# A change to a kernel

A Trainium2 kernel in Tile for eight cores. Each change is traced through the code before it is run; then its result is given, and at the end why.

## The inputs

From the reference program:

~~~python
D_MODEL = 1024
BATCH = 1
SEQ = 256
DEPTH = 2
CHUNK = 64
Q_BLOCK = 128
HEAD_DIM = 64
N_HEADS_DIFF = 4
N_HEADS_SB = 4
N_HEADS_FOX = 4
DIFF_VDIM = 2 * HEAD_DIM
WIDTH_DIFF = N_HEADS_DIFF * DIFF_VDIM
WIDTH_SB = N_HEADS_SB * HEAD_DIM
WIDTH_FOX = N_HEADS_FOX * HEAD_DIM
N_BRANCH = 3
ROPE_THETA = 10000.0
N_EXPERTS = 8
TOP_K = 2
D_FF = 3584
ALPHA = (2 * DEPTH) ** 0.25
BETA = (8 * DEPTH) ** -0.25
N_DENSE = (DEPTH + 1) // 2
N_MOE = DEPTH // 2
SPLIT_SIZES = (
    N_HEADS_DIFF * 2 * HEAD_DIM,
    N_HEADS_DIFF * 2 * HEAD_DIM,
    WIDTH_DIFF,
    WIDTH_SB, WIDTH_SB, WIDTH_SB,
    WIDTH_FOX, WIDTH_FOX, WIDTH_FOX,
    N_HEADS_FOX,
    N_BRANCH * D_MODEL,
)
N_IN = sum(SPLIT_SIZES)
kernel_name = "hybrid_diff_stickbreak_fox_moe_deepnorm"
~~~

The reference program's inputs, by name, type and shape, before any split over the cores:

~~~text
x: bfloat16 [1, 256, 1024]
ln_in_g: bfloat16 [1024]
ln_in_b: bfloat16 [1024]
w_in: bfloat16 [2, 1024, 6148]
b_forget: bfloat16 [2, 4]
lam_q1: bfloat16 [2, 64]
lam_k1: bfloat16 [2, 64]
lam_q2: bfloat16 [2, 64]
lam_k2: bfloat16 [2, 64]
diff_norm_g: bfloat16 [2, 128]
w_up_diff: bfloat16 [2, 512, 1024]
w_up_sb: bfloat16 [2, 256, 1024]
w_up_fox: bfloat16 [2, 256, 1024]
w_out: bfloat16 [2, 1024, 1024]
ln_mix_g: bfloat16 [2, 1024]
ln_mix_b: bfloat16 [2, 1024]
ln_ffn_g: bfloat16 [2, 1024]
ln_ffn_b: bfloat16 [2, 1024]
w_gate_dense: bfloat16 [1, 1024, 3584]
w_up_dense: bfloat16 [1, 1024, 3584]
w_down_dense: bfloat16 [1, 3584, 1024]
w_router: bfloat16 [1, 1024, 8]
b_router: bfloat16 [1, 8]
w_gate_moe: bfloat16 [1, 8, 1024, 3584]
w_up_moe: bfloat16 [1, 8, 1024, 3584]
w_down_moe: bfloat16 [1, 8, 3584, 1024]
~~~

## The kernel

This version passes the check below.

~~~python
import math
import numpy as np
import concourse.bass as bass
from concourse import mybir
S = 256
D = 1024
DFF = 3584
FFC = DFF // 8
NIN = 6148
ALPHA = 4.0 ** 0.25
AF = mybir.ActivationFunctionType
AL = mybir.AluOpType
AX = mybir.AxisListType
GROUPS = [list(range(8))]
ALL = ("core_a", "core_b", "hbm")
def input_shard_spec():
    return {
        "w_up_diff": (None, None, ALL),
        "w_up_sb": (None, None, ALL),
        "w_up_fox": (None, None, ALL),
        "w_out": (None, ALL, None),
        "w_gate_dense": (None, None, ALL),
        "w_up_dense": (None, None, ALL),
        "w_down_dense": (None, ALL, None),
        "w_gate_moe": (None, ALL, None, None),
        "w_up_moe": (None, ALL, None, None),
        "w_down_moe": (None, ALL, None, None),
    }
def _tables():
    import ml_dtypes
    inv = 10000.0 ** (-np.arange(32, dtype=np.float32) / 32)
    ang = np.arange(S, dtype=np.float32)[:, None] * inv[None, :]
    p = np.arange(128)
    cos = np.cos(ang)[:, p % 32].T
    sin = np.sin(ang)[:, p % 32].T * np.where(p % 64 < 32, -1.0, 1.0)[:, None]
    cf = np.zeros((2, 128, 644), np.float32)
    cf[0, :, 0:256] = cos
    cf[0, :, 256:512] = sin[p ^ 32]
    cf[1, :, 0:256] = 1.0
    cf[0, :, 512:640] = 1.0
    cf[1, :, 576:640] = 1.0
    cf[0, :, 640:644] = [1.0, 0.0, -0.5, 0.0]
    cf[1, :, 640:644] = [0.0, 1.0, 0.0, 0.0]
    neg = -1e30
    cb = np.zeros((2, 128, 384), np.float32)
    k = np.arange(128)
    cb[0, :, 0:128] = np.where(k[None] // 64 <= k[:, None] // 64, 0, neg)
    cb[1, :, 0:128] = np.where(k[None] <= k[:, None], 0, neg)
    cb[:, :, 128:256] = np.where(k[:, None] < k[None], 0, neg)
    cb[:, p, 256 + (p ^ 32)] = 1.0
    eye = np.eye(128, dtype=np.float32)
    j = np.arange(128)
    cg = np.zeros((128, 384), np.float32)
    cg[:, 0:128] = -(j[:, None] >= j[None, :]).astype(np.float32)
    cg[:, 128:256] = -(j[:, None] <= j[None, :]).astype(np.float32)
    cg[:, 256:384] = -1.0
    es = np.zeros((8, 128, 8), np.float32)
    for c in range(8):
        es[c, :, c] = 1.0
    tb = np.zeros((128, 512), np.float32)
    tb[:, 0:128] = (j[:, None] < j[None, :]).astype(np.float32)
    tb[:, 128:256] = 1.0
    tb[:, 256:512] = np.arange(256)[None]
    lsel = np.zeros((2, 256), np.float32)
    lsel[0, 0:128] = 1.0
    lsel[1, 128:256] = 1.0
    b = ml_dtypes.bfloat16
    return cf, cb.astype(b), cg, es, tb.astype(b), lsel, eye.astype(b)
def kernel(tc, ins, outs):
    nc = tc.nc
    bf = mybir.dt.bfloat16
    f32 = mybir.dt.float32
    pid = nc.sync.partition_id()
    sf = nc.sync.snap(pid // 4)
    head = nc.sync.snap(pid % 4)
    h64 = nc.sync.snap(head * 64)
    hd64 = nc.sync.snap(head * 64 * (1 - sf))
    cf_np, cb_np, cg_np, es_np, tb_np, lsel_np, eye_np = _tables()
    d_cf = nc.inline_tensor(cf_np, name="tab_cf")
    d_id = nc.inline_tensor(eye_np, name="tab_id")
    d_cb = nc.inline_tensor(cb_np, name="tab_cb")
    d_cg = nc.inline_tensor(cg_np, name="tab_cg")
    d_es = nc.inline_tensor(es_np, name="tab_es")
    d_tb = nc.inline_tensor(tb_np, name="tab_tb")
    d_ls = nc.inline_tensor(lsel_np, name="tab_ls")
    from contextlib import ExitStack
    with ExitStack() as st:
        big = st.enter_context(tc.sbuf_pool(name="big", bufs=1))
        act = st.enter_context(tc.sbuf_pool(name="act", bufs=1))
        pp = st.enter_context(tc.psum_pool(name="pp", bufs=7))
        pw_ = st.enter_context(tc.psum_pool(name="pwarm", bufs=1))
        stm = ExitStack()
        mix = stm.enter_context(tc.sbuf_pool(name="mix", bufs=1))
        con = wrk = mix
        def bank(dt=f32, n=512):
            return pp.tile([128, n], dt, tag="bank", name="bank")
        def ld(out, in_, after=None, eng=None):
            d = (eng or nc.sync).dma_start(out=out, in_=in_)
            if after is not None:
                tc.add_manual_dep(d.ins, after.ins.name, mybir.DependencyInfo(mybir.DependencyClass.Sync, mybir.DependencyReason.DATA), reason="pace")
            return d
        sched = st.enter_context(tc.manual_schedule(engines={mybir.EngineType.SP}))
        nc.scalar.preload_act_table_set("natural_log_exp_and_others")
        xa = con.tile([128, 2, D], bf, tag="mt", name="xa")
        xsrc = ins["x"][0].rearrange("(t p) f -> t p f", p=128)
        ld(out=xa[:, 0, :], in_=xsrc[0])
        ld(out=xa[:, 1, :], in_=xsrc[1], eng=nc.scalar)
        idt = act.tile([128, 128], bf, name="idt")
        ld(out=idt[:], in_=d_id[:, :])
        ident = idt[:]
        xt = con.tile([32, D], bf, tag="sg", name="xt")
        wtile = act.tile([128, 512], bf, name="wtile")
        nc.vector.memset(wtile[:], 0.5)
        wbank = pw_.tile([128, 512], f32, name="wbank")
        onest = act.tile([128, 128], bf, name="onest")
        nc.vector.memset(onest[:], 1.0 / 1024)
        onesm = onest[:]
        def warm(n, cols=512):
            for _ in range(n):
                tc.keep_in_program_order(nc.tensor.matmul(wbank[:, 0:cols], onesm, wtile[:, 0:cols], start=True, stop=True))
        warm(8)
        prow = con.tile([82, 128], bf, name="prow")
        prow0 = con.tile([16, 128], bf, name="prow0")
        ld(out=prow0[0:8, :], in_=ins["ln_in_g"][:].rearrange("(c f) -> c f", f=128), eng=nc.scalar)
        ld(out=prow0[8:16, :], in_=ins["ln_in_b"][:].rearrange("(c f) -> c f", f=128), eng=nc.scalar)
        WQ = 385
        KB = 1024
        OFF_DN = 90 * KB
        lamt = con.tile([2, 4, 64], bf, name="lamt")
        lsel = con.tile([2, 256], f32, name="lsel")
        small = [(lamt[:, i, :], ins[nm][:, :]) for i, nm in enumerate(("lam_q1", "lam_k1", "lam_q2", "lam_k2"))]
        small.append((lsel[:], d_ls[:, :]))
        for i, nm in enumerate(("ln_mix_g", "ln_mix_b", "ln_ffn_g", "ln_ffn_b")):
            small.append((prow[16 * i : 16 * i + 16, :], ins[nm][:, :].rearrange("l (c f) -> (l c) f", f=128)))
        small.append((prow[64:66, :], ins["diff_norm_g"][:, :]))
        def load_qkv(l, after=None):
            w = mix.tile([128, 8, WQ], bf, tag="wqkv", name=f"wqkv{l}")
            wi = ins["w_in"][l]
            for i, (bd, bs) in enumerate(((0, 1536), (64, 2304), (512, 1792), (576, 2560), (1024, 2048), (1088, 2816))):
                off = h64 + hd64 + sf * (bs - bd) + bd
                ld(out=w[:, :, 64 * i : 64 * i + 64], in_=wi[:, bass.ds(off, 64)].rearrange("(k p) f -> p k f", p=128), after=after)
                for _ in range(min(2, len(small))):
                    ld(*small.pop(0))
            ld(out=w[:, :, 384:385], in_=wi[:, bass.ds(head + 3072, 1)].rearrange("(k p) f -> p k f", p=128), after=after)
            return w
        def load_gates(l, after=None):
            w = mix.tile([128, 8, 384], bf, tag="wgt", name=f"wgt{l}")
            for b in range(3):
                ld(out=w[:, :, b * 128 : b * 128 + 128],
                   in_=ins["w_in"][l][:, bass.ds(pid * 128 + (3076 + b * 1024), 128)].rearrange("(k p) f -> p k f", p=128), after=after)
            return w
        wsf = con.tile([128, 2, 4, 128], bf, name="wsf")
        nc.gpsimd.memset(wsf[64:128, 0], 0.0)
        nc.gpsimd.memset(wsf[0:64, 1], 0.0)
        def load_mix(l, after=None):
            wu = con.tile([128, 4, 128], bf, tag="wu", name=f"wu{l}")
            ld(out=wu[:], in_=ins["w_up_diff"][l].rearrange("(h p) f -> p h f", p=128), after=after)
            ld(out=wsf[0:64, 0], in_=ins["w_up_sb"][l].rearrange("(h p) f -> p h f", p=64), after=after)
            ld(out=wsf[64:128, 1], in_=ins["w_up_fox"][l].rearrange("(h p) f -> p h f", p=64), after=after)
            wo = con.tile([128, D], bf, tag="wo", name=f"wo{l}")
            ld(out=wo[:], in_=ins["w_out"][l], after=after)
            return wu, wo
        wq = [load_qkv(0), None]
        ld(out=xt[:], in_=ins["x"][0, bass.ds(pid * 32, 32), :])
        cf = con.tile([128, 644], f32, name="cf")
        ld(out=cf[:], in_=d_cf[bass.ds(sf, 1), :, :].rearrange("o p f -> p (o f)"))
        cb = con.tile([128, 384], bf, name="cb")
        ld(out=cb[:], in_=d_cb[bass.ds(sf, 1), :, :].rearrange("o p f -> p (o f)"))
        cg = con.tile([128, 384], f32, name="cg")
        ld(out=cg[:], in_=d_cg[:, :])
        sel, nsel, srms = cf[:, 640:641], cf[:, 641:642], cf[:, 642:643]
        vat = [con.tile([128, 2, 128], bf, name=f"vat{l}") for l in range(2)]
        for l in range(2):
            nc.gpsimd.memset(vat[l][:], 0.0)
        bfg = con.tile([1, 2], bf, name="bfg")
        ld(out=bfg[:], in_=ins["b_forget"][:, bass.ds(head, 1)].rearrange("l o -> o l"))
        wg = [load_gates(0), None]
        wmix = [load_mix(0), None]
        wdgu = big.tile([128, 8, 2 * FFC], bf, offset=OFF_DN, name="wdgu")
        wdd = big.tile([128, 4, D], bf, offset=OFF_DN + 14 * KB, name="wdd")
        tb = act.tile([128, 512], bf, name="tb")
        ld(out=tb[:], in_=d_tb[:, :])
        esel = act.tile([128, 8], f32, name="esel")
        ld(out=esel[:], in_=d_es[bass.ds(pid, 1), :, :].rearrange("o p f -> p (o f)"))
        wr = act.tile([128, 8, 8], bf, name="wr")
        ld(out=wdgu[:, :, 0:448], in_=ins["w_gate_dense"][0].rearrange("(k p) f -> p k f", p=128))
        ld(out=wdgu[:, :, 512:896], in_=ins["w_up_dense"][0][:, 0:384].rearrange("(k p) f -> p k f", p=128))
        ld(out=wdgu[:, :, 448:512], in_=ins["w_up_dense"][0][:, 384:448].rearrange("(k p) f -> p k f", p=128))
        ld(out=wr[:], in_=ins["w_router"][0].rearrange("(k p) f -> p k f", p=128))
        brt = act.tile([1, 8], bf, name="brt")
        ld(out=brt[:], in_=ins["b_router"][:, :])
        ones1 = act.tile([1, 128], bf, name="ones1")
        nc.vector.memset(ones1[:], 1.0)
        onesv = con.tile([128, 128], bf, name="onesv")
        nc.vector.memset(onesv[:], 1.0 / 128)
        eps5 = act.tile([128, 1], f32, name="eps5")
        nc.vector.memset(eps5[:], 1e-5)
        eps6 = con.tile([128, 1], f32, name="eps6")
        nc.vector.memset(eps6[:], 1e-6)
        prm0 = act.tile([128, 16], f32, name="prm0")
        pt0 = bank(bf, 1024)
        nc.tensor.transpose(pt0[:, 0:16], prow0[:], ident[0:16, 0:16])
        nc.vector.tensor_copy(prm0[:], pt0[:, 0:16])
        st6 = con.tile([128, 2, 2, 6], f32, name="st6")
        mv = con.tile([128, 2, 2], f32, name="mv")
        lnx = con.tile([128, 2], f32, name="lnx")
        rsx = con.tile([128, 2], f32, name="rsx")
        xn = con.tile([128, 2, D], bf, tag="th", name="xn")
        def new_hT():
            return [act.tile([128, 4, S], bf, tag=f"hT{i}", name=f"hT{i}") for i in range(2)]
        def feat(tiles):
            return lambda c: tiles[c // 4][:, c % 4, :]
        hT = feat(new_hT())
        for t in range(2):
            for j in range(2):
                nc.vector.bn_stats(st6[:, t, j, :], xa[:, t, j * 512 : j * 512 + 512])
            nc.vector.bn_aggr(mv[:, t, :], st6[:, t, :, :])
            nc.scalar.activation(lnx[:, t : t + 1], mv[:, t, 1:2], AF.Ln, bias=eps5[:])
            nc.scalar.activation(rsx[:, t : t + 1], lnx[:, t : t + 1], AF.Exp, scale=-0.5)
            nc.vector.tensor_scalar(out=xn[:, t, :], in0=xa[:, t, :], scalar1=mv[:, t, 0:1], scalar2=rsx[:, t : t + 1], op0=AL.subtract, op1=AL.mult)
        for i in range(4):
            b = bank(bf, 1024)
            for j in range(2):
                c = 2 * i + j
                for t in range(2):
                    nc.tensor.transpose(b[:, j * 256 + t * 128 : j * 256 + t * 128 + 128], xn[:, t, c * 128 : c * 128 + 128], ident)
            for j in range(2):
                c = 2 * i + j
                if i % 2 == 0:
                    nc.vector.tensor_scalar(out=hT(c), in0=b[:, j * 256 : j * 256 + 256], scalar1=prm0[:, c : c + 1], scalar2=prm0[:, 8 + c : 9 + c], op0=AL.mult, op1=AL.add)
                else:
                    nc.scalar.activation(hT(c), b[:, j * 256 : j * 256 + 256], AF.Identity, scale=prm0[:, c : c + 1], bias=prm0[:, 8 + c : 9 + c])
        prm = act.tile([128, 82], f32, name="prm")
        def col8(i):
            return prm[:, i * 8 : i * 8 + 8].unsqueeze(2).to_broadcast([128, 8, 32])
        WA, WB, WC = 2, 2, 10
        def exchange(pairs, **kw):
            with tc.collective(replica_groups=GROUPS, shared_outs=[o[:] for o, _ in pairs], sems=len(pairs)) as cc:
                incs = [cc.remote_dma_broadcast_einops(o[:], src, remote_sem=sem, **kw) for (o, src), sem in zip(pairs, cc.sems)]
                for (o, _), sem, inc in zip(pairs, cc.sems, incs):
                    cc.wait_inc(sem, inc, acquire=[o[:]])
        def pl_act(name):
            return tc.keep_in_program_order(nc.scalar.preload_act_table_set(name))
        def layernorm(zp, gi, bi, outs_, filler=None):
            zb = act.tile([128, 2, 8, 32], bf, name="zb")
            nc.scalar.copy(zb[:, 0, 0:4, :].rearrange("p c t -> p (c t)"), zp[0])
            nc.scalar.activation(zb[:, 1, 0:4, :].rearrange("p c t -> p (c t)"), zp[0], AF.Square)
            nc.vector.tensor_copy(zb[:, 0, 4:8, :].rearrange("p c t -> p (c t)"), zp[1])
            nc.vector.tensor_tensor(out=zb[:, 1, 4:8, :], in0=zb[:, 0, 4:8, :], in1=zb[:, 0, 4:8, :], op=AL.mult)
            ps = bank()
            for c in range(8):
                m = nc.tensor.matmul(ps[:, 0:64].rearrange("p (a t) -> p a t", a=2), onesm, zb[:, :, c, :], start=c == 0, stop=c == 7)
                if c == 0:
                    tc.keep_in_program_order(m)
            if filler:
                filler()
            mom = act.tile([128, 2, 32], f32, name="mom")
            nc.vector.tensor_copy(mom[:].rearrange("p a t -> p (a t)"), ps[:, 0:64])
            mean = mom[:, 0, :]
            m2 = act.tile([128, 32], f32, name="m2")
            nc.vector.tensor_tensor(out=m2[:], in0=mean, in1=mean, op=AL.mult)
            t1 = act.tile([128, 8, 32], f32, name="t1")
            var = act.tile([128, 32], f32, name="var")
            nc.vector.tensor_tensor(out=var[:], in0=mom[:, 1, :], in1=m2[:], op=AL.subtract)
            for i in range(2):
                nc.vector.tensor_tensor(out=t1[:, 4 * i : 4 * i + 4, :], in0=zp[i].rearrange("p (c t) -> p c t", c=4), in1=mean.unsqueeze(1).to_broadcast([128, 4, 32]), op=AL.subtract)
            lnv = act.tile([128, 32], f32, name="lnv")
            nc.scalar.activation(lnv[:], var[:], AF.Ln, bias=eps5[:])
            rstd = act.tile([128, 32], f32, name="rstd")
            nc.scalar.activation(rstd[:], lnv[:], AF.Exp, scale=-0.5)
            t2 = act.tile([128, 8, 32], f32, name="t2")
            for i in range(2):
                cs = slice(4 * i, 4 * i + 4)
                nc.vector.tensor_tensor(out=t2[:, cs, :], in0=t1[:, cs, :], in1=col8(gi)[:, cs, :], op=AL.mult)
            t3 = act.tile([128, 8, 32], f32, tag="t1", name="t3")
            for i in range(2):
                cs = slice(4 * i, 4 * i + 4)
                nc.vector.tensor_tensor(out=t3[:, cs, :], in0=t2[:, cs, :], in1=rstd[:].unsqueeze(1).to_broadcast([128, 4, 32]), op=AL.mult)
            for i in range(2):
                cs = slice(4 * i, 4 * i + 4)
                a = nc.vector.tensor_tensor(out=outs_[i], in0=t3[:, cs, :], in1=col8(bi)[:, cs, :], op=AL.add)
            return a, t3
        def gather_h(zp, gi, bi, hook=None):
            hs = [act.tile([128, 4, 32], bf, tag=f"hs{i}", name=f"hs{i}") for i in range(2)]
            res = act.tile([128, 8, 32], f32, tag="res", name="res")
            a, t3 = layernorm(zp, gi, bi, [h[:] for h in hs], lambda: warm(WC))
            tiles = new_hT()
            exchange([(tiles[i], hs[i][:]) for i in range(2)], repeat="R p c t -> S p c (R t)")
            a = nc.vector.tensor_tensor(out=res[:], in0=t3[:], in1=col8(bi), op=AL.add)
            if hook:
                hook(a)
            return feat(tiles), res
        def residual_psum(res):
            zp = [bank(), bank()]
            for i in range(2):
                m = nc.tensor.matmul(zp[i][:, 0:128], aident[:], res[:, 4 * i : 4 * i + 4, :].rearrange("p c t -> p (c t)"), start=True, stop=False, skip_group_check=True)
                tc.keep_in_program_order(m)
            return [b[:, 0:128] for b in zp]
        def new_send():
            return [act.tile([128, 8, 4, 32], bf, tag=f"send{i}", name=f"send{i}") for i in range(2)]
        def send_copy(send, i, b, scale=1.0):
            o = send[i // 2][:, :, 2 * (i % 2) : 2 * (i % 2) + 2, :].rearrange("p s c t -> p c s t")
            src = b[:].rearrange("p (c s t) -> p c s t", c=2, s=8)
            if i % 2 == 0:
                return nc.vector.tensor_scalar(out=o, in0=src, scalar1=scale, scalar2=None, op0=AL.mult)
            return nc.scalar.activation(o, src, AF.Copy, scale=scale)
        def reduce_partials(send, a, res, hook=None):
            recv = [act.tile([128, 8, 4, 32], bf, tag=f"recv{i}", name=f"recv{i}") for i in range(2)]
            a = pl_act("natural_log_exp_and_others")
            if hook:
                hook(a)
            zp = residual_psum(res)
            warm(WA)
            exchange([(recv[i], send[i][:]) for i in range(2)], rearrange="R p S c t -> S p R c t")
            for i in range(2):
                for r in range(8):
                    nc.tensor.matmul(zp[i], ident, recv[i][:, r, :, :].rearrange("p c t -> p (c t)"), start=False, stop=r == 7, skip_group_check=True)
            warm(WB)
            return zp
        aident = act.tile([128, 128], f32, name="aident")
        nlam = con.tile([128, 2], f32, name="nlam")
        gdn = con.tile([128, 2], f32, name="gdn")
        def parameters():
            pt = bank(bf, 1024)
            nc.tensor.transpose(pt[:, 0:66], prow[0:66, :], ident[0:66, 0:66])
            nc.vector.tensor_copy(prm[:, 16:82], pt[:, 0:66])
            nc.vector.tensor_copy(prm[:, 0:16], prm0[:])
            lp = con.tile([2, 2, 64], f32, name="lp")
            nc.vector.tensor_tensor(out=lp[:], in0=lamt[:, 0::2, :], in1=lamt[:, 1::2, :], op=AL.mult)
            ls2 = con.tile([2, 2], f32, name="ls2")
            nc.vector.tensor_reduce(ls2[:], lp[:], axis=AX.X, op=AL.add)
            le2 = con.tile([2, 2], f32, name="le2")
            nc.scalar.activation(le2[:], ls2[:], AF.Exp)
            ldif = con.tile([2, 1], f32, name="ldif")
            nc.vector.tensor_tensor(out=ldif[:], in0=le2[:, 1:2], in1=le2[:, 0:1], op=AL.subtract)
            plam = bank()
            for l in range(2):
                li = 0.8 - 0.6 * math.exp(-0.3 * l)
                nc.tensor.matmul(plam[:, l : l + 1], lsel[:, l * 128 : l * 128 + 128], ldif[:], start=True, stop=True)
                nc.vector.tensor_scalar(out=nlam[:, l : l + 1], in0=plam[:, l : l + 1], scalar1=-li, scalar2=sel, op0=AL.add, op1=AL.mult)
                nc.vector.tensor_scalar(out=nlam[:, l : l + 1], in0=nlam[:, l : l + 1], scalar1=nsel, scalar2=None, op0=AL.add)
                nc.vector.tensor_scalar(out=gdn[:, l : l + 1], in0=prm[:, 80 + l : 81 + l], scalar1=1.0 - li, scalar2=sel, op0=AL.mult, op1=AL.mult)
                nc.vector.tensor_scalar(out=gdn[:, l : l + 1], in0=gdn[:, l : l + 1], scalar1=nsel, scalar2=None, op0=AL.add)
        res0 = act.tile([128, 8, 32], f32, tag="res", name="res")
        def input_residual():
            px = bank(bf, 1024)
            for c in range(8):
                nc.tensor.transpose(px[:, c * 32 : c * 32 + 32], xt[:, c * 128 : c * 128 + 128], ident[0:32, 0:32])
            nc.vector.tensor_scalar(out=aident[:], in0=ident, scalar1=ALPHA, scalar2=None, op0=AL.mult)
            layernorm([px[:, 0:128], px[:, 128:256]], 0, 1, [res0[:, 0:4, :], res0[:, 4:8, :]])
        def mixer(l, hT, res, h_up=None, h_red=None, h_mid=None):
            w = wq[l]
            def proj(ps, lo, hi, lhs, rhs, start_bank):
                a = None
                for c in range(8):
                    m = nc.tensor.matmul(ps[:, lo:hi], lhs(c), rhs(c), start=(c == 0 and start_bank), stop=c == 7, skip_group_check=True)
                    a = a or m
                return a
            hc = lambda c: hT(c)
            pq, pk = bank(), bank()
            for hf in range(2):
                for b, lo in ((pq, 0), (pk, 128)):
                    for c in range(4 * hf, 4 * hf + 4):
                        nc.tensor.matmul(b[:, 0:256], w[:, c, lo : lo + 128], hT(c), start=c == 0, stop=c == 7)
            pv = bank()
            def values(t):
                proj(pv, t * 256, t * 256 + 129, lambda c: hT(c)[:, t * 128 : t * 128 + 128], lambda c: w[:, c, 256:385], t == 0)
                nc.tensor.matmul(pv[:, t * 256 + 128 : t * 256 + 129], ones1[:], bfg[:, l : l + 1], start=False, stop=True, skip_group_check=True)
            qr = wrk.tile([128, 512], bf, name="qr")
            rope = []
            for i, src in enumerate((pq, pk)):
                qc = wrk.tile([128, 256], bf, name=f"qc{i}")
                qs = wrk.tile([128, 256], bf, name=f"qs{i}")
                nc.vector.tensor_tensor(out=qc[:], in0=src[:, 0:256], in1=cf[:, 0:256], op=AL.mult)
                nc.vector.tensor_tensor(out=qs[:], in0=src[:, 0:256], in1=cf[:, 256:512], op=AL.mult)
                rope.append((qc, qs))
            values(0)
            for i, (qc, qs) in enumerate(rope):
                b = bank()
                nc.tensor.matmul(b[:, 0:256], ident, qc[:], start=True, stop=False)
                nc.tensor.matmul(b[:, 0:256], cb[:, 256:384], qs[:], start=False, stop=True)
                if i == 0:
                    nc.scalar.activation(qr[:, 0:256], b[:, 0:256], AF.Copy, scale=0.125)
                else:
                    nc.vector.tensor_copy(qr[:, 256:512], b[:, 0:256])
            values(1)
            pg = [bank(), bank()]
            def gate(b):
                for c in range(8):
                    nc.tensor.matmul(pg[b // 2][:, (b % 2) * 256 : (b % 2) * 256 + 256], wg[l][:, c, b * 128 : b * 128 + 128], hT(c), start=c == 0, stop=c == 7)
            q, k = qr[:, 0:256], qr[:, 256:512]
            fp = pv[:].rearrange("p (t f) -> p t f", t=2)[:, :, 128]
            fa = wrk.tile([128, 2], f32, name="fa")
            nc.scalar.activation(fa[:], fp, AF.Abs)
            fe = wrk.tile([128, 2], f32, name="fe")
            nc.scalar.activation(fe[:], fa[:], AF.Exp, scale=-1.0)
            fl = wrk.tile([128, 2], f32, name="fl")
            nc.scalar.activation(fl[:], fe[:], AF.Ln, bias=1.0)
            lf = wrk.tile([128, 2], f32, name="lf")
            nc.vector.scalar_tensor_tensor(out=lf[:], in0=fp, scalar=0.0, in1=fl[:], op0=AL.min, op1=AL.subtract)
            lfb = wrk.tile([128, 2, 128], f32, name="lfb")
            nc.vector.tensor_scalar(out=lfb[:], in0=lf[:].unsqueeze(2).to_broadcast([128, 2, 128]), scalar1=nsel, scalar2=None, op0=AL.mult)
            vp = pv[:].rearrange("p (t f) -> p t f", t=2)
            v = wrk.tile([128, 2, 128], bf, name="v")
            nc.scalar.copy(v[:], vp[:, :, 0:128])
            va = vat[l]
            nc.gpsimd.tensor_scalar(out=va[:, :, 0:64], in0=v[:, :, 0:64], scalar1=nsel, scalar2=None, op0=AL.mult)
            v0 = wrk.tile([128, 2, 128], bf, name="v0")
            nc.gpsimd.tensor_scalar(out=v0[:], in0=v[:], scalar1=sel, scalar2=None, op0=AL.mult)
            v1 = wrk.tile([128, 2, 128], bf, name="v1")
            nc.gpsimd.tensor_tensor(out=v1[:], in0=v[:], in1=cf[:, 512:640].unsqueeze(1).to_broadcast([128, 2, 128]), op=AL.mult)
            mm = nc.tensor.matmul
            kw = dict(skip_group_check=True)
            psb = bank()
            mm(psb[:, 0:128], ident, cb[:, 128:256], start=True, stop=False, **kw)
            mm(psb[:, 256:384], ident, cb[:, 128:256], start=False, stop=False, **kw)
            mm(psb[:, 0:256], k[0:64, 0:128], q[0:64, :], start=False, stop=False, **kw)
            mm(psb[:, 256:384], k[0:64, 128:256], q[0:64, 128:256], start=False, stop=False, **kw)
            ss = []
            for m in range(2):
                b = bank()
                r = slice(64 * m, 64 * m + 64)
                mm(b[:, 0:128], ident, cb[:, 0:128], start=True, stop=False, **kw)
                mm(b[:, 256:384], ident, cb[:, 0:128], start=False, stop=False, **kw)
                mm(b[:, 0:128], q[r, 0:128], k[r, 0:128], start=False, stop=m == 0, **kw)
                mm(b[:, 128:384], q[r, 128:256], k[r, 0:256], start=False, stop=m == 0, **kw)
                if m == 1:
                    mm(b[:, 0:128], lfb[:, 0, :], cg[:, 128:256], start=False, stop=True, **kw)
                    mm(b[:, 128:384], lfb[:, 0, :], cg[:, 128:384], start=False, stop=False, **kw)
                    mm(b[:, 256:384], lfb[:, 1, :], cg[:, 128:256], start=False, stop=True, **kw)
                ss.append(b)
            if l == 1:
                gate(0)
            sa = wrk.tile([128, 384], f32, name="sa")
            nc.scalar.activation(sa[:], psb[:, 0:384], AF.Abs)
            se = wrk.tile([128, 384], f32, name="se")
            nc.scalar.activation(se[:], sa[:], AF.Exp, scale=-1.0)
            sl = wrk.tile([128, 384], f32, name="sl")
            nc.scalar.activation(sl[:], se[:], AF.Ln, bias=1.0)
            su = wrk.tile([128, 384], f32, name="su")
            nc.vector.scalar_tensor_tensor(out=su[:], in0=psb[:, 0:384], scalar=0.0, in1=sl[:], op0=AL.max, op1=AL.add)
            mm(psb[:, 0:384], cg[:, 0:128], su[:], start=False, stop=False, **kw)
            mm(psb[:, 128:256], cg[:, 256:384], su[:, 256:384], start=False, stop=True, **kw)
            if h_mid:
                parameters()
            gate(l)
            sat = wrk.tile([128, 384], bf, name="sat")
            nc.scalar.activation(sat[:], psb[:, 0:384], AF.Exp)
            nmx = wrk.tile([128, 2, 2], f32, name="nmx")
            ssum = wrk.tile([128, 2, 2], f32, name="ssum")
            rs = wrk.tile([128, 2, 2], f32, name="rs")
            pr = wrk.tile([128, 2, 384], bf, name="pr")
            dg = wrk.tile([128, 2, 2, 128], bf, name="dg")
            wT = wrk.tile([128, 2, 384], bf, name="wT")
            po = bank()
            for m in range(2):
                for qi, (lo, hi) in enumerate(((0, 128), (128, 384))):
                    nc.vector.tensor_reduce(nmx[:, m, qi : qi + 1], ss[m][:, lo:hi], axis=AX.X, op=AL.max, negate=True)
                    nc.scalar.activation(pr[:, m, lo:hi], ss[m][:, lo:hi], AF.Exp, bias=nmx[:, m, qi : qi + 1], accum_out=ssum[:, m, qi : qi + 1])
                nc.vector.reciprocal(rs[:, m, :], ssum[:, m, :])
                for qi in range(2):
                    if m == 0:
                        nc.vector.tensor_scalar(out=dg[:, m, qi, :], in0=ident, scalar1=rs[:, m, qi : qi + 1], scalar2=None, op0=AL.mult)
                    else:
                        nc.vector.tensor_scalar(out=dg[:, m, qi, :], in0=ident, scalar1=rs[:, m, qi : qi + 1], scalar2=nlam[:, l : l + 1], op0=AL.mult, op1=AL.mult)
            for m in range(2):
                pT = bank()
                for i, qi in enumerate((0, 1, 1)):
                    mm(pT[:, 128 * i : 128 * i + 128], pr[:, m, 128 * i : 128 * i + 128], dg[:, m, qi, :], start=True, stop=True, **kw)
                if m == 0:
                    nc.scalar.copy(wT[:, m, :], pT[:, 0:384])
                    if l == 0:
                        gate(1)
                else:
                    nc.vector.tensor_copy(wT[:, m, :], pT[:, 0:384])
            terms = [(va, sat), (v0, wT[:, 0, :]), (v1, wT[:, 1, :])]
            first = True
            for vv, ww in terms:
                for kb, wl, ol, n in ((0, 0, 0, 256), (1, 256, 128, 128)):
                    mm(po[:, ol : ol + n], vv[:, kb, :], ww[:, wl : wl + n], start=first, stop=vv is v1, **kw)
                    first = False
            osq = wrk.tile([128, 256], bf, name="osq")
            nc.scalar.activation(osq[:], po[:, 0:256], AF.Square)
            pms = bank()
            mm(pms[:, 0:256], onesv[:], osq[:], start=True, stop=True)
            lms = wrk.tile([128, 256], f32, name="lms")
            nc.scalar.activation(lms[:], pms[:, 0:256], AF.Ln, bias=eps6[:])
            rms = wrk.tile([128, 256], f32, name="rms")
            ex = nc.scalar.activation(rms[:], lms[:], AF.Exp, scale=srms)
            osend = [mix.tile([128, 128], bf, tag=f"osend{t}", name=f"osend{t}") for t in range(2)]
            for t in range(2):
                r = slice(t * 128, t * 128 + 128)
                a = nc.vector.scalar_tensor_tensor(out=osend[t][:], in0=po[:, r], scalar=gdn[:, l : l + 1], in1=rms[:, r], op0=AL.mult, op1=AL.mult)
            gate(2)
            warm(6)
            wu, wo = wmix[l]
            oall = [mix.tile([128, 8, 128], bf, tag=f"oall{t}", name=f"oall{t}") for t in range(2)]
            exchange([(oall[t], osend[t][:]) for t in range(2)], repeat="R p q -> S p R q")
            ctx = tc.issue_after(ex.ins)
            ctx.__enter__()
            a = pl_act("silu_and_others")
            if h_up:
                h_up(a)
            th = wrk.tile([128, 3, 256], f32, tag="th", bufs=1, name="th")
            g0 = nc.scalar.activation(th[:, 0:2, :].rearrange("p b t -> p (b t)"), pg[0][:], AF.Tanh, scale=0.5)
            nc.scalar.activation(th[:, 2, :], pg[1][:, 0:256], AF.Tanh, scale=0.5)
            ctx.__exit__(None, None, None)
            if h_mid:
                h_mid()
            pu = [bank(), bank()]
            mg = wrk.tile([128, 256], bf, name="mg")
            mt = wrk.tile([128, 2, 3, 128], f32, tag="mt", bufs=1, name="mt")
            ma = wrk.tile([128, 2, 128], f32, name="ma")
            for t in range(2):
                r = slice(t * 128, t * 128 + 128)
                for b in range(3):
                    for h in range(4):
                        mm(pu[t][:, b * 128 : b * 128 + 128], wu[:, h, :] if b == 0 else wsf[:, b - 1, h, :], oall[t][:, h if b == 0 else 4 + h, :], start=h == 0, stop=h == 3, **kw)
            warm(2)
            mtt = lambda t: nc.vector.scalar_tensor_tensor(out=mt[:, t], in0=th[:, :, t * 128 : t * 128 + 128], scalar=1.0, in1=pu[t][:, 0:384].rearrange("p (b t) -> p b t", b=3), op0=AL.add, op1=AL.mult)
            mta = lambda t: nc.vector.tensor_tensor(out=ma[:, t, :], in0=mt[:, t, 0, :], in1=mt[:, t, 1, :], op=AL.add)
            mtg = lambda t: nc.vector.tensor_tensor(out=mg[:, t * 128 : t * 128 + 128], in0=ma[:, t, :], in1=mt[:, t, 2, :], op=AL.add)
            for f in (mtt, mta, mtg):
                f(0)
            for f in (mtt, mta, mtg):
                f(1)
            bks = [bank() for _ in range(4)]
            for t in range(2):
                for i in range(4):
                    for j in range(2):
                        f = (2 * i + j) * 128
                        mm(bks[i][:, j * 256 + t * 128 : j * 256 + t * 128 + 128], wo[:, f : f + 128], mg[:, t * 128 : t * 128 + 128], start=True, stop=True, **kw)
            send = new_send()
            for i in range(4):
                a = send_copy(send, i, bks[i], 0.5)
            return reduce_partials(send, a, res, h_red)
        def dn_d(a):
            ld(out=wdd[:, 0:3, :], in_=ins["w_down_dense"][0][0:384, :].rearrange("(k p) f -> p k f", p=128), after=a)
            ld(out=wdd[:, 3, :], in_=ins["w_down_dense"][0][320:448, :], after=a)
        wme = {}
        moe_q = [(nm, j, i) for j in range(7) for nm in ("w_gate_moe", "w_up_moe") for i in range(2)]
        def moe_load(n, a):
            for _ in range(min(n, len(moe_q))):
                nm, j, i = moe_q.pop(0)
                if (nm, j) not in wme:
                    wme[nm, j] = big.tile([128, 8, 512], bf, offset=8 * KB * len(wme), name=f"{nm}{j}")
                ld(out=wme[nm, j][:, :, i * 256 : i * 256 + 256], in_=ins[nm][0, 0, :, j * 512 + i * 256 : j * 512 + i * 256 + 256].rearrange("(k p) f -> p k f", p=128), after=a)
        def window(n, *first):
            def hook(a):
                for f in first:
                    f(a)
                moe_load(n, a)
            return hook
        def load_qkv1(a):
            wq[1] = load_qkv(1, a)
        def load_mix1(a):
            wg[1] = load_gates(1, a)
            wmix[1] = load_mix(1, a)
        zz = mixer(0, hT, res0, window(1, dn_d), window(2), input_residual)
        hT, res = gather_h(zz, 2, 4, window(4, load_qkv1))
        pl_act("silu_and_others")
        aT = mix.tile([128, 4, 256], bf, tag="aT", name="aT")
        nc.gpsimd.memset(aT[0:64, 3, :], 0.0)
        for m in (0, 1, 2, 3):
            b = bank()
            for j, f in enumerate((128 * m, 512 + 128 * m) if m < 3 else (384,)):
                for c in range(8):
                    nc.tensor.matmul(b[:, j * 256 : j * 256 + 256], wdgu[:, c, f : f + 128], hT(c), start=c == 0, stop=c == 7)
            sg = wrk.tile([128, 256], f32, tag="sg", name="sg")
            if m < 3:
                nc.scalar.activation(sg[:], b[:, 0:256], AF.Silu)
                nc.vector.tensor_tensor(out=aT[:, m, :], in0=sg[:], in1=b[:, 256:512], op=AL.mult)
            else:
                nc.scalar.activation(sg[64:128, :], b[0:64, 0:256], AF.Silu)
                nc.vector.tensor_tensor(out=aT[64:128, 3, :], in0=sg[64:128, :], in1=b[64:128, 0:256], op=AL.mult)
        send = new_send()
        for i in range(4):
            b = bank()
            for j in range(2):
                f = (2 * i + j) * 128
                for k in range(4):
                    nc.tensor.matmul(b[:, j * 256 : j * 256 + 256], wdd[:, k, f : f + 128], aT[:, k, :], start=k == 0, stop=k == 3)
            a = send_copy(send, i, b)
        zz = reduce_partials(send, a, res, window(2))
        hT, res = gather_h(zz, 6, 8, window(4, load_mix1))
        zz = mixer(1, hT, res, window(3), window(2))
        stm.close()
        moe = st.enter_context(tc.sbuf_pool(name="moe", bufs=1, reuse_waits="tile"))
        hT, res = gather_h(zz, 3, 5, window(99))
        pl_act("silu_and_others")
        wdn = {}
        pl = bank()
        for t in range(2):
            for c in range(8):
                nc.tensor.matmul(pl[:, t * 8 : t * 8 + 8], hT(c)[:, t * 128 : t * 128 + 128], wr[:, c, :], start=c == 0, stop=False, skip_group_check=True)
            nc.tensor.matmul(pl[:, t * 8 : t * 8 + 8], ones1[:], brt[:], start=False, stop=True, skip_group_check=True)
        ht = moe.tile([128, 2, D], bf, name="ht")
        for i in range(2):
            for t in range(2):
                b = bank(bf, 1024)
                for c in range(4):
                    nc.tensor.transpose(b[:, c * 128 : c * 128 + 128], hT(4 * i + c)[:, t * 128 : t * 128 + 128], ident)
                if i + t < 2:
                    nc.scalar.copy(ht[:, t, i * 512 : i * 512 + 512], b[:, 0:512])
        mx8 = moe.tile([128, 2, 8], f32, name="mx8")
        for t in range(2):
            nc.vector.max(mx8[:, t, :], pl[:, t * 8 : t * 8 + 8])
        lsl = moe.tile([128, 2, 8], f32, name="lsl")
        nc.vector.tensor_tensor(out=lsl[:], in0=pl[:, 0:16].rearrange("p (t e) -> p t e", t=2), in1=esel[:].unsqueeze(1).to_broadcast([128, 2, 8]), op=AL.mult)
        le = moe.tile([128, 2], f32, name="le")
        nc.vector.tensor_reduce(le[:], lsl[:], axis=AX.X, op=AL.add)
        selb = moe.tile([128, 2], bf, name="selb")
        nc.vector.tensor_tensor(out=selb[:], in0=le[:], in1=mx8[:, :, 1], op=AL.is_ge)
        sel = moe.tile([128, 2], f32, name="sel")
        nc.vector.tensor_tensor(out=sel[:], in0=le[:], in1=mx8[:, :, 1], op=AL.is_ge)
        ppos = bank()
        nc.tensor.matmul(ppos[:, 0:1], tb[:, 0:128], selb[:, 0:1], start=True, stop=True, skip_group_check=True)
        nc.tensor.matmul(ppos[:, 1:2], tb[:, 0:128], selb[:, 1:2], start=True, stop=False, skip_group_check=True)
        nc.tensor.matmul(ppos[:, 1:2], tb[:, 128:256], selb[:, 0:1], start=False, stop=True, skip_group_check=True)
        nc.vector.tensor_copy(ht[:, 1, 512:1024], b[:, 0:512])
        pos = moe.tile([128, 2], f32, name="pos")
        nc.vector.tensor_copy(pos[:], ppos[:, 0:2])
        so = moe.tile([128, 2, 256], bf, name="so")
        for lo in (0, 128):
            for t in range(2):
                nc.vector.tensor_scalar(out=so[:, t, lo : lo + 128], in0=tb[:, 256 + lo : 384 + lo], scalar1=pos[:, t : t + 1], scalar2=sel[:, t : t + 1], op0=AL.is_equal, op1=AL.mult)
        def expert(s0):
            hg = moe.tile([128, 8, 128], bf, name=f"hg{s0}", tag="hgy")
            for i in range(4):
                b = bank()
                for j in range(2):
                    c = 2 * i + j
                    for t in range(2):
                        nc.tensor.matmul(b[:, j * 128 : j * 128 + 128], ht[:, t, c * 128 : c * 128 + 128], so[:, t, s0 : s0 + 128], start=t == 0, stop=t == 1)
                if i % 2 == 0:
                    nc.vector.tensor_copy(hg[:, 2 * i : 2 * i + 2, :].rearrange("p c s -> p (c s)"), b[:, 0:256])
                else:
                    nc.scalar.copy(hg[:, 2 * i : 2 * i + 2, :].rearrange("p c s -> p (c s)"), b[:, 0:256])
            aM = moe.tile([128, 28, 128], bf, name=f"aM{s0}", tag="aM")
            for j in range(7):
                bg, bu = bank(), bank()
                for nm, b in (("w_gate_moe", bg), ("w_up_moe", bu)):
                    for i in range(4):
                        for c in range(8):
                            nc.tensor.matmul(b[:, i * 128 : i * 128 + 128], wme[nm, j][:, c, i * 128 : i * 128 + 128], hg[:, c, :], start=c == 0, stop=c == 7)
                if j == 0:
                    ws = moe.tile([128, 2], f32, name="ws")
                    nc.vector.tensor_tensor(out=ws[:], in0=mx8[:, :, 0], in1=mx8[:, :, 1], op=AL.add)
                    wd = moe.tile([128, 2], f32, name="wd")
                    nc.vector.scalar_tensor_tensor(out=wd[:], in0=ws[:], scalar=-0.5, in1=le[:], op0=AL.mult, op1=AL.add)
                    wt = moe.tile([128, 2], f32, name="wt")
                    nc.scalar.activation(wt[:], wd[:], AF.Tanh)
                    wv = moe.tile([128, 2], f32, name="wv")
                    nc.vector.tensor_scalar(out=wv[:], in0=wt[:], scalar1=0.5, scalar2=0.5, op0=AL.mult, op1=AL.add)
                    whl = moe.tile([128, 2, 2], bf, name="whl")
                    nc.vector.tensor_copy(whl[:, :, 0], wv[:])
                    nc.vector.tensor_tensor(out=whl[:, :, 1], in0=wv[:], in1=whl[:, :, 0], op=AL.subtract)
                    pws = bank()
                    for t in range(2):
                        nc.tensor.matmul(pws[:, 0:2], so[:, t, s0 : s0 + 128], whl[:, t, :], start=t == 0, stop=t == 1)
                    wsl = moe.tile([128, 1], f32, name=f"wsl{s0}", tag="wsl")
                    nc.vector.tensor_reduce(wsl[:], pws[:, 0:2], axis=AX.X, op=AL.add)
                    pst = bank(bf, 1024)
                    for t in range(2):
                        nc.tensor.transpose(pst[:, t * 128 : t * 128 + 128], so[:, t, s0 : s0 + 128], ident)
                    sT = moe.tile([128, 256], bf, name=f"sT{s0}", tag="sT")
                    nc.vector.tensor_copy(sT[:], pst[:, 0:256])
                sg = moe.tile([128, 512], bf, tag="sg", name="sg", bufs=2)
                nc.scalar.activation(sg[:], bg[:], AF.Silu)
                nc.vector.tensor_tensor(out=aM[:, 4 * j : 4 * j + 4, :].rearrange("p j t -> p (j t)"), in0=sg[:], in1=bu[:], op=AL.mult)
            yg = moe.tile([128, D], bf, name=f"yg{s0}", tag="hgy")
            send = new_send()
            parts = ((0, 512), (512, 768), (768, 1024))
            py = [bank() for _ in parts]
            def scatter(i):
                lo, hi = parts[i]
                nc.vector.tensor_scalar(out=yg[:, lo:hi], in0=py[i][:, 0 : hi - lo], scalar1=wsl[:], scalar2=None, op0=AL.mult)
                for c in range(lo // 128, hi // 128):
                    b = bank()
                    nc.tensor.matmul(b[:, 0:256], yg[:, c * 128 : c * 128 + 128], sT[:], start=True, stop=True)
                    o = send[c // 4][:, :, c % 4, :]
                    src = b[:, 0:256].rearrange("p (s t) -> p s t", s=8)
                    if c % 2 == 0:
                        nc.vector.tensor_copy(o, src)
                    else:
                        a = nc.scalar.copy(o, src)
                return a
            for i, (lo, hi) in enumerate(parts):
                for k in range(28):
                    nc.tensor.matmul(py[i][:, 0 : hi - lo], aM[:, k, :], wdn[lo // 512, k // 4][:, k % 4, lo % 512 : lo % 512 + hi - lo], start=k == 0, stop=k == 27)
                    if i > 0 and k == 9:
                        scatter(i - 1)
            return send, scatter(2)
        for i in range(2):
            for k in range(7):
                t = moe.tile([128, 4, 512], bf, name=f"wdn{i}_{k}")
                ld(out=t[:], in_=ins["w_down_moe"][0, 0, k * 512 : k * 512 + 512, i * 512 : i * 512 + 512].rearrange("(k p) f -> p k f", p=128))
                wdn[i, k] = t
        send, a = expert(0)
        zz = reduce_partials(send, a, res)
        ho = [moe.tile([128, 4, 32], bf, name=f"ho{i}") for i in range(2)]
        layernorm(zz, 7, 9, [h[:] for h in ho])
        fin = [moe.tile([32, 512], bf, tag="sg", bufs=2, name=f"fin{i}") for i in range(2)]
        for i in range(2):
            b = bank(bf, 1024)
            for c in range(4):
                nc.tensor.transpose(b[0:32, c * 128 : c * 128 + 128], ho[i][:, c, :], ident)
            if i == 0:
                nc.vector.tensor_copy(fin[i][:], b[0:32, 0:512])
            else:
                nc.scalar.copy(fin[i][:], b[0:32, 0:512])
        fall = [big.tile([32, 8, 512], bf, offset=8 * KB * i, name=f"fall{i}") for i in range(2)]
        exchange([(fall[i], fin[i][:]) for i in range(2)], repeat="R p f -> S p R f")
        dst = outs[0][0].rearrange("(r p) f -> p r f", p=32)
        nc.sync.dma_start(out=dst[:, :, 0:512], in_=fall[0][:])
        nc.scalar.dma_start(out=dst[:, :, 512:1024], in_=fall[1][:])
~~~

## The check

Each version is built for the chip and then run in the instruction-level simulator with its race detector on. The run must end, and the outputs must be finite and agree with the reference within bounds. A version can fail by a data race, a semaphore race, a deadlock, NaN or inf, wrong values, a read of memory that it has not written, or a refusal by the build. The simulator fills memory that was never written with NaN and refuses most reads of bytes that still belong to an earlier tile. Tile gives a tile its slot at its first write; tiles of one tag take their slots in the order in which the code first writes them, while other ready work may be reordered; a deadlock over slots is found when the kernel is built.

## Change 1, to the kernel above

~~~diff
--- before.py
+++ after.py
@@ -109,6 +109,7 @@
         ld(out=idt[:], in_=d_id[:, :])
         ident = idt[:]
         xt = con.tile([32, D], bf, tag="sg", name="xt")
+        ld(out=xt[:], in_=ins["x"][0, bass.ds(pid * 32, 32), :])
         wtile = act.tile([128, 512], bf, name="wtile")
         nc.vector.memset(wtile[:], 0.5)
         wbank = pw_.tile([128, 512], f32, name="wbank")
@@ -161,7 +162,6 @@
             ld(out=wo[:], in_=ins["w_out"][l], after=after)
             return wu, wo
         wq = [load_qkv(0), None]
-        ld(out=xt[:], in_=ins["x"][0, bass.ds(pid * 32, 32), :])
         cf = con.tile([128, 644], f32, name="cf")
         ld(out=cf[:], in_=d_cf[bass.ds(sf, 1), :, :].rearrange("o p f -> p (o f)"))
         cb = con.tile([128, 384], bf, name="cb")
@@ -348,7 +348,7 @@
                 nc.tensor.transpose(px[:, c * 32 : c * 32 + 32], xt[:, c * 128 : c * 128 + 128], ident[0:32, 0:32])
             nc.vector.tensor_scalar(out=aident[:], in0=ident, scalar1=ALPHA, scalar2=None, op0=AL.mult)
             layernorm([px[:, 0:128], px[:, 128:256]], 0, 1, [res0[:, 0:4, :], res0[:, 4:8, :]])
-        def mixer(l, hT, res, h_up=None, h_red=None, h_mid=None):
+        def mixer(l, hT, res, h_up=None, h_red=None):
             w = wq[l]
             def proj(ps, lo, hi, lhs, rhs, start_bank):
                 a = None
@@ -441,7 +441,7 @@
             nc.vector.scalar_tensor_tensor(out=su[:], in0=psb[:, 0:384], scalar=0.0, in1=sl[:], op0=AL.max, op1=AL.add)
             mm(psb[:, 0:384], cg[:, 0:128], su[:], start=False, stop=False, **kw)
             mm(psb[:, 128:256], cg[:, 256:384], su[:, 256:384], start=False, stop=True, **kw)
-            if h_mid:
+            if l == 0:
                 parameters()
             gate(l)
             sat = wrk.tile([128, 384], bf, name="sat")
@@ -505,8 +505,6 @@
             g0 = nc.scalar.activation(th[:, 0:2, :].rearrange("p b t -> p (b t)"), pg[0][:], AF.Tanh, scale=0.5)
             nc.scalar.activation(th[:, 2, :], pg[1][:, 0:256], AF.Tanh, scale=0.5)
             ctx.__exit__(None, None, None)
-            if h_mid:
-                h_mid()
             pu = [bank(), bank()]
             mg = wrk.tile([128, 256], bf, name="mg")
             mt = wrk.tile([128, 2, 3, 128], f32, tag="mt", bufs=1, name="mt")
@@ -556,7 +554,8 @@
         def load_mix1(a):
             wg[1] = load_gates(1, a)
             wmix[1] = load_mix(1, a)
-        zz = mixer(0, hT, res0, window(1, dn_d), window(2), input_residual)
+        input_residual()
+        zz = mixer(0, hT, res0, window(1, dn_d), window(2))
         hT, res = gather_h(zz, 2, 4, window(4, load_qkv1))
         pl_act("silu_and_others")
         aT = mix.tile([128, 4, 256], bf, tag="aT", name="aT")
~~~

### Trace

1. The hunks, in order.
   - Hunks 1 and 2: `ld(out=xt[:], ...)` moves from after `load_qkv(0)` to just after the declaration of `xt` (mix pool, tag `sg`, [32, 1024] bf16).
   - Hunk 3: `mixer` loses the argument `h_mid`.
   - Hunk 4: the test before `parameters()` becomes `if l == 0:`.
   - Hunk 5: the call `h_mid()` after the Tanh activations is removed.
   - Hunk 6: `input_residual()` is called before `mixer(0, ...)`, which now gets two hooks. It touches `px`, `aident`, `res0`, the layernorm scratch and the `prm` columns read through `col8`.

2. The xt load. Does the earlier write disturb tag `sg`? The tag's other tile in mix is `sg` of the dense layer, first written after mixer 0. `xt` remains the first writer, and its reader, the transpose into `px`, is still ahead of that `sg`. The source rows pid*32 to pid*32+31 run from 0..31 at core 0 to 224..255 at core 7, inside 256. `pid` is defined at the top of `kernel`. The load stays on the SP queue, and the transposes wait for its completion. This closes.

3. `parameters()`. Formerly `h_mid` was given only to `mixer(0, ...)`, so the test was true for l = 0 alone. `if l == 0:` gives the same single call at the same place. `mixer(1, hT, res, window(3), window(2))` passes no third hook. The signature agrees with both calls, so no argument error arises.

4. The moved `input_residual()`, operand by operand.
   - `xt` is loaded and `ident` is loaded.
   - `px` is bank(bf, 1024), which is 2048 bytes, one bank. Its eight transposes write columns 0 to 255, and 128 + 128 of them are read.
   - `aident` is written here from `ident`. Its first reader is `residual_psum` in `reduce_partials`, later in mixer 0.
   - `onesm` and `eps5` were memset above.
   - `zb`, `mom`, `m2`, `t1`, `var`, `lnv`, `rstd`, `t2`, `t3` are written inside `layernorm` before they are read. `t3` shares tag `t1`, and `t1` is last read by the two multiplications into `t2`, which precede t3's write.

5. One operand is left: `col8(gi)` with gi = 0 and `col8(bi)` with bi = 1. Who writes those bytes? `col8` is `prm[:, i * 8 : i * 8 + 8]`, so the reads are `prm[:, 0:8]` and `prm[:, 8:16]`. The tile is `prm = act.tile([128, 82], f32, name="prm")`.

6. The writers of `prm`. The earlier pass over `xa` writes `prm0`, a different tile: `nc.vector.tensor_copy(prm0[:], pt0[:, 0:16])`. `prm` is written in two places only, both in `parameters()`: `prm[:, 16:82]` from `pt` and `prm[:, 0:16]` from `prm0`. `parameters()` is called inside `mixer(0)`, after the `su` matmuls.

7. Order before and after. In the old code `h_mid()` stood after the Tanh pair, well behind `parameters()` of the same mixer call, so columns 0 to 15 had been written. In the new code `input_residual()` is traced before `mixer(0)` is entered. Trip i = 0 of the t2 loop reads `col8(0)[:, 0:4, :]`, which is `prm[:, 0:4]`; i = 1 reads `prm[:, 4:8]`; the last additions read `prm[:, 8:16]`. None has an earlier writer under that name.

8. Can scheduling repair this? Dependencies follow the order in which accesses are traced, so the later copy into `prm` is a write after this read and is held behind it. The read therefore has no producer. It also precedes the first write, at which the tile gets its slot, so the bytes read belong to no written tile. If the read were carried out, the fill would be NaN and would pass through `t2`, `t3` and `res0` into `zp`.

9. Remaining places. Hook `window(1, dn_d)` lands on `h_up` and `window(2)` on `h_red`, as before, so the `moe_q` counts do not change. The removed `h_mid()` carried no explicit wait. `layernorm` uses two banks, `px` and `ps`, of the seven, and they are released before the projections need them all.

10. Weighing. Hunks 1 to 5 close. Hunk 6 reads `prm[:, 0:16]` before anything has written it, on every core and every schedule. NaN would only be a consequence of that read. The forecast is a refusal at the read of memory never written.

Verdict before the run: it reads memory that it has not written, or goes out of bounds (chance of passing: 3 in 100).

### Result

The version read memory that it had not written, or went out of bounds.

~~~text
concourse.bass_interp.WorkerFailure: Worker process crashed during simulation: 1 (exit code 1), 2 (exit code 1), 3 (exit code 1), 4 (exit code 1), 5 (exit code 1), 6 (exit code 1), 7 (exit code 1), 8 (exit code 1)
Worker 1 raised RuntimeError: Attempt to read data for sbuf tensor prm_255 (id: 44) accessed memory that's uninitialized
(The other workers' errors are in this exception's `raised`, and on stderr.)
~~~

## Trying a fix

Steps 5 to 8 already find it: `prm_255` in the message is `prm`, whose columns 0 to 15 `input_residual()` reads unwritten. Worker 1 raised it; all eight crashed. The copy from `prm0` must come before that call, and needs only `prm0`.

~~~diff
--- before.py
+++ after.py
@@ -232,4 +232,5 @@
                     nc.scalar.activation(hT(c), b[:, j * 256 : j * 256 + 256], AF.Identity, scale=prm0[:, c : c + 1], bias=prm0[:, 8 + c : 9 + c])
         prm = act.tile([128, 82], f32, name="prm")
+        nc.vector.tensor_copy(prm[:, 0:16], prm0[:])
         def col8(i):
             return prm[:, i * 8 : i * 8 + 8].unsqueeze(2).to_broadcast([128, 8, 32])
@@ -325,5 +326,4 @@
             nc.tensor.transpose(pt[:, 0:66], prow[0:66, :], ident[0:66, 0:66])
             nc.vector.tensor_copy(prm[:, 16:82], pt[:, 0:66])
-            nc.vector.tensor_copy(prm[:, 0:16], prm0[:])
             lp = con.tile([2, 2, 64], f32, name="lp")
             nc.vector.tensor_tensor(out=lp[:], in0=lamt[:, 0::2, :], in1=lamt[:, 1::2, :], op=AL.mult)
~~~

The copy now precedes both `col8` reads, and `prm0` is complete by then. `parameters()` still fills columns 16 to 81 before `gdn` and the later norms read them. No tile or bank is added. The residual risk is in what the run now reaches for the first time, behind the refused read. Chance of passing: 92 in 100.

The patched version passed the check.

The run confirms that the earlier copy supplies `prm[:, 0:16]` and that no second fault stood behind the read; the patched version was not run on a chip. The patch cures the fault and keeps the early `input_residual()`. It gives up no part of the change, only the copy's old place in `parameters()`. Neither hunk was tested alone.

## Why change 1 failed

The rule is in the check's text: bytes must be written before they are read. Before the change, `h_mid()` ran after `parameters()` in the same `mixer` call, and that order protected the read.

On a chip (not run) the code would scale and shift the input residual by whatever the SBUF bytes held, so `res0` would be wrong there too.

The trace in hindsight. The forecast was right, and by the real cause. Steps 5 to 7 decided it. The result agrees with step 8's answer that scheduling does not rescue the read.

Step 4's "`t3` shares tag `t1`, and `t1` is last read by the two multiplications into `t2`, which precede t3's write" stands, since `layernorm` has no later read of `t1`. Step 9's "released before the projections need them all" was not counted out, so it rested on a guess; the patched version keeps the early call and passes. Step 6 is false in "The earlier pass over `xa` writes `prm0`": the copy from `pt0`, which holds the transposed `prow0`, writes it, and the normalization of `xa` that follows does not touch it; the later writes of `hT` read it, and so does the copy into `prm[:, 0:16]`. The point that `prm0` is a different tile from `prm` stands.

To carry over. When a call is moved ahead of a setup function, list every tile its helpers read, including through closures such as `col8`, and find the earlier write of the very columns read, in that tile rather than in one of a similar name such as `prm0`.
